# A change to a kernel

A Trainium2 kernel in raw Bass. Each change is traced through the code before it is run; then its result is given, and at the end why.

## The inputs

From the reference program:

~~~python
D_MODEL = 1024
BATCH = 1
SEQ = 1024
DEPTH = 1
DN_HEADS = 4
DN_DK = 128
DN_DV = 128
CONV_K = 4
CHUNK = 64
DSA_HEADS = 8
DSA_DH = 64
Q_RANK = 256
KV_RANK = 128
IDX_HEADS = 8
IDX_DIM = 64
TOPK_MAX = 256
Q_BLOCK = 128
NUM_BUCKETS = 32
MAX_DISTANCE = 128
MEM_LEN = 256
X_HEADS = 4
X_DH = D_MODEL // X_HEADS
D_FF = -(-8 * D_MODEL // (3 * 256)) * 256
EPS = 1e-6
DN_QK_W = DN_HEADS * DN_DK
DN_V_W = DN_HEADS * DN_DV
PROJ_SIZES = (DN_QK_W, DN_QK_W, DN_V_W, DN_V_W, DN_HEADS, DN_HEADS, Q_RANK, KV_RANK, IDX_DIM, IDX_HEADS)
PROJ_OUT = sum(PROJ_SIZES)
MIX_WIDTH = DN_V_W + DSA_HEADS * DSA_DH
DEPTH_2 = 2
D_MIX = D_MODEL
FOX_HEADS = 8
FOX_HEAD_DIM = 64
FOX_W = FOX_HEADS * FOX_HEAD_DIM
MLA_HEADS = 8
MLA_NOPE = 64
MLA_ROPE = 32
MLA_V = 64
MLA_W = MLA_HEADS * MLA_V
Q_LORA = 256
KV_LORA = 128
ROPE_THETA = 10000.0
IN_SIZES = (FOX_W, FOX_W, FOX_W, FOX_HEADS, FOX_W,
            Q_LORA, KV_LORA, MLA_ROPE, MLA_W)
_drawn_inputs = setup_inputs
def setup_inputs(seed=0):
    out = dict(first_inputs(seed))
    for name, value in second_inputs(seed + 1).items():
        if name != "x":
            out[name + "_2"] = value
    return out
def setup_inputs(seed=0):
    import zlib
    import numpy as np
    out = dict(_drawn_inputs(seed))
    spreads = {}
    factors = {'dn_norm_g': 6.552,
     'q_norm_g': 4.763,
     'kv_norm_g': 8.0,
     'kidx_ln_g': 4.658,
     'kidx_ln_b': 5.944,
     'g_xattn': 8.0,
     'g_mem': 8.0,
     'g_ffn': 4.178,
     'g_final': 3.095,
     'norm_g_2': 8.0,
     'b_ada_2': 5.47,
     'q_norm_g_2': 8.0,
     'w_uq_2': 2.744,
     'kv_norm_g_2': 8.0,
     'final_g_2': 2.782}
    for name, (base, spread) in spreads.items():
        noise = np.random.default_rng([zlib.crc32(name.encode()), seed]).standard_normal(out[name].shape)
        drawn = base * np.exp(spread * noise) if base else spread * noise
        out[name] = __import__('jax').numpy.asarray(drawn.astype(out[name].dtype))
    for name, factor in factors.items():
        out[name] = (out[name] * factor).astype(out[name].dtype)
    return out
~~~

## The kernel

This version passes the check below. Parts that the changes do not touch are left out, as marked.

~~~python
from contextlib import ExitStack, contextmanager
import numpy as np
import concourse.bass as bass
from concourse import mybir
F32 = mybir.dt.float32
F32R = mybir.dt.float32r
I32 = mybir.dt.int32
BF16 = mybir.dt.bfloat16
ALU = mybir.AluOpType
ACT = mybir.ActivationFunctionType
AX_X = mybir.AxisListType.X
ds = bass.ds
P = 128
BANK = 512
SEQ = 1024
D = 1024
KD = D // P
NT = SEQ // P
HALVES = SEQ // BANK
# ... lines 20 to 38 left out
CHUNK = 64
# ... lines 40 to 60 left out
def shape_constants():
# ... lines 62 to 64 left out
    out["c_ident"] = np.eye(P, dtype=f)
# ... lines 66 to 176 left out
        for at, n, src in pieces:
# ... lines 178 to 193 left out
    def multiply(self, pe, i, b, cols, out, hi, lo, kt=None, norm=None):
# ... lines 195 to 216 left out
def load_stage(nc, const, src, tiles, dst, small, row_sums):
    with stage(nc) as st:
        rows = [st.sb(f"rows{t}", [P, D]) for t in range(tiles)]
        tps = [st.ps(f"tps{s}", [P, KD, P]) for s in range(2)]
        unread = [st.sb(f"squares{s}", [P, D]) for s in range(2)]
        small_in, ident_in, row_in = st.sem("small_in"), st.sem("ident_in"), [st.sem(f"row_in{t}") for t in range(tiles)]
        squared, turned, copied = st.sem("squared"), st.sem("turned"), st.sem("copied")
        with nc.Block() as block:
# ... lines 225 to 231 left out
            def _(pe):
                pe.wait_ge(ident_in, 16)
                for t in range(tiles):
                    pe.wait_ge(row_in[t], 16)
                    wait(pe, copied, t - 1)
                    for k in range(KD):
                        last = nc.tensor.transpose(tps[t % 2][:, k, :], rows[t][:, k * P:(k + 1) * P], const["c_ident"][:, :])
                    last.then_inc(turned, 1)
            @block.scalar
            def _(act):
                for tile, at in small[1:]:
                    act.dma_start(tile, at).then_inc(small_in, 16)
                for t in range(tiles):
                    act.wait_ge(row_in[t], 16)
                    wait(act, squared, t - 1)
                    nc.scalar.activation(unread[t % 2][:, :], rows[t][:, :], ACT.Square, accum_out=row_sums[:, t:t + 1]).then_inc(squared, 1)
# ... lines 248 to 250 left out
                    dve.wait_ge(turned, t + 1)
                    nc.vector.tensor_copy(dst[:, :, t * P:(t + 1) * P], tps[t % 2][:, :, :]).then_inc(copied, 1)
# ... lines 253 to 258 stand in the diff
        self.nc, self.const, self.tiles, self.scale, self.groups, self.slots = nc, const, tiles, scale, groups, slots
        self.var, self.root, self.inv, self.fix = (st.sb(f"{n}_tok", [P, groups * tiles]) for n in ("var", "root", "inv", "fix"))
        self.sums, self.wide = psum or (st.ps("token_sums", [P, groups * tiles])[:, :], [st.ps(f"spread{s}", [P, tiles * P])[:, :] for s in range(self.slots)])
# ... lines 262 to 286 left out
    def pe_spread(self, pe, g=0):
        pe.wait_ge(self.step, self.STEPS)
        wait(pe, self.read, g - self.slots + 1)
        for t in range(self.tiles):
            at = g * self.tiles + t
            last = self.nc.tensor.matmul(self.wide[g % self.slots][:, t * P:(t + 1) * P], self.inv[:, at:at + 1].to_broadcast([P, P]), self.const["c_ident"][:, :],
                                         start=True, stop=True)
        last.then_inc(self.spread, 1)
class Normed:
    def __init__(self, st, nc, const, src, kt, n, gain, hi=None, lo=None, out=None, shift=None, scratch=None, psum=None, ssq=None, on_dve=False, row_sums=None):
        self.on_dve, self.ident = on_dve, const["c_ident"][:, :]
        self.nc, self.src, self.kt, self.gain, self.hi, self.lo, self.out, self.shift = nc, src, kt, gain, hi, lo, out, shift
# ... lines 299 to 307 left out
        return InverseRoot(st, nc, const, tiles, scale, 1, psum=psum)
# ... lines 309 to 328 left out
    def pe_sum(self, pe):
        if self.row_sums is not None:
            return
        if not self.summed:
            pe.wait_ge(self.added, self.kt)
# ... lines 334 to 342 stand in the diff
            dve.wait_ge(self.squared[k % 2], k // 2 + 1)
            if k == 0:
                v.tensor_copy(self.ssq, self.sq[0]).then_inc(self.added, 1)
# ... lines 346 to 380 left out
class NormedTwice(Normed):
    def __init__(self, st, nc, const, src, kt, n, gain, hi, lo, shift, scratch, ssq, first_gain, ssq_gained):
        super().__init__(st, nc, const, src, kt, n, gain, hi=hi, lo=lo, shift=shift, scratch=scratch, ssq=ssq)
        self.const, self.ssq_gained, self.first_gain, self.second_gain = const, ssq_gained, first_gain, gain
# ... lines 385 to 387 left out
        return InverseRoot(st, nc, const, tiles, scale, 1, groups=2, psum=psum)
# ... lines 389 to 402 left out
    def pe_first_spread(self, pe):
        n = self.ir.tiles
        pe.wait_ge(self.scaled, self.kt)
        for t in range(n):
            last = self.nc.tensor.matmul(self.ir.wide[0][:, t * P:(t + 1) * P], self.ir.inv[:, n + t:n + t + 1].to_broadcast([P, P]), self.ident, start=True, stop=True)
# ... lines 408 to 433 left out
def final_stage(nc, const, gain, x_T, ssq, out):
    with stage(nc) as st:
# ... lines 436 to 440 left out
        with nc.Block() as block:
            @block.tensor
            def _(pe):
                ir.pe_sum(pe, 0, ssq)
                for t in range(NT):
                    wait(pe, scaled[t % 2], t // 2)
                    for k in range(KD):
                        last = nc.tensor.transpose(tps[t % 2][:, k, :], x_T[:, k, t * P:(t + 1) * P], const["c_ident"][:, :])
# ... lines 449 to 472 left out
class MemoryNorm:
    def __init__(self, st, nc, const, src, gain, hi, lo, rows):
        self.nc, self.const, self.src = nc, const, src
# ... lines 476 to 484 left out
    def pe(self, pe, j):
        if j < 2:
            pe.wait_ge(self.row_in[j], 16)
            wait(pe, self.copied, j)
            for k in range(KD):
                last = self.nc.tensor.transpose(self.tps[:, k, :], self.rows[j][:, k * P:(k + 1) * P], self.const["c_ident"][:, :])
# ... lines 491 to 513 left out
def project_stage(nc, const, w, y_T, hi, lo, x_T, ssq, gate=None, saved=None, ahead=None):
    with stage(nc) as st:
        sw = SplitWeights(st, nc, KD, [1, 1], const["c_ones"], ahead=ahead)
        acc = [st.ps(f"acc{s}", [P, HALVES, BANK]) for s in range(2)]
# ... lines 518 to 520 left out
        with nc.Block() as block:
# ... lines 522 to 535 left out
            def _(act):
                for k in range(KD):
                    nc.scalar.activation(hi[:, k, :], y_T[:, k, :], ACT.Copy).then_inc(rounded, 1)
                for j in range(KD):
                    act.wait_ge(added[j % 2], j // 2 + 1)
# ... lines 541 to 552 stand in the diff
                    dve.wait_ge(rounded, k + 1)
                    nc.vector.tensor_tensor(lo[:, k, :], y_T[:, k, :], hi[:, k, :].bitcast(F32), ALU.subtract).then_inc(y_split.sem, 1)
                if saved is not None:
                    dve.wait_ge(x_back, 16)
                for j in range(KD):
                    dve.wait_ge(sw.used[j % 2], j // 2 + 1)
                    x_n, sums = x_T[:, j, :], acc[j % 2][:, :, :].rearrange("p h n -> p (h n)")
# ... lines 560 to 568 left out
        self.nc, self.ones, self.w, (self.hi, self.lo) = nc, const["c_ones"], w, ahead
# ... lines 570 to 581 left out
def ffn_stage(nc, const, w_gate, w_up, w_down, hi, lo, x_T, norm, dram, mods, y_T, turns_T, next_gain, ssq, ssq_gained):
    with stage(nc) as st:
# ... lines 584 to 590 left out
        p_g, p_u = st.ps("p_g", [P, HALVES, BANK]), st.ps("p_u", [P, HALVES, BANK])
# ... lines 592 to 629 left out
        def up_mm(pe, i, s):
            f = 2 * i + s
            wait(pe, product, HALVES * f)
            sw.multiply(pe, f, 1, P, [p_u[:, h, :] for h in range(HALVES)], halves_of(hi), halves_of(lo))
# ... lines 634 to 670 left out
        def product_of(dve, i, s):
# ... lines 672 to 675 left out
            for h in range(HALVES):
                cols = slice(h * BANK, (h + 1) * BANK)
                nc.vector.tensor_tensor(act_f[:, cols], act_g[:, cols], p_u[:, h, :], ALU.mult).then_inc(product, 1)
# ... lines 679 to 703 left out
        with nc.Block() as block:
# ... lines 705 to 734 left out
            def _(pe):
                norm.pe(pe, p_u[:, 0, :])
                gate_mm(pe, 0, 0)
                for i in both_ends(pe, n_pairs):
                    up_mm(pe, i, 0)
                    gate_mm(pe, i, 1)
                    up_mm(pe, i, 1)
# ... lines 742 to 748 stand in the diff
                norm.act(act)
                ada.act_row(act)
# ... lines 751 to 871 left out
class Softmax:
    def __init__(self, st, nc, const, heads, widths, dv, probs, probs_T, mask=None, sparse=None, grid=None, order=None, turned=False):
        self.nc, self.const, self.widths, self.dv, self.mask, self.sparse = nc, const, widths, dv, mask, sparse
# ... lines 875 to 878 left out
        self.S = [st.ps(f"S{s}", [P, HALVES, BANK]) for s in range(2)]
# ... lines 880 to 904 left out
    def pe(self, pe, i, score, value):
        nc, before, after = self.nc, self.steps.before, self.steps.after
        def scores(u):
            s, head, t, w = self.unit(u)
            wait(pe, self.scores_read[s], before(i, u))
            score(head, t, w, self.S[s]).then_inc(self.scores_ready[s], 1)
        def turn(u):
# ... lines 912 to 915 left out
            for k in range(w // P):
                last = nc.tensor.transpose(self.PT[:, k // 4, (k % 4) * P:(k % 4 + 1) * P],
                                           self.probs[u % self.depth][:, k * P:(k + 1) * P], self.const["c_ident"][:, :])
# ... lines 919 to 943 left out
    def dve(self, dve, i, out, far=None):
        nc, before, after = self.nc, self.steps.before, self.steps.after
        def maximum(u):
            s, head, t, w = self.unit(u)
            dve.wait_ge(self.scores_ready[s], after(i, u))
            src = self.S[s][:, :, :].rearrange("p h n -> p (h n)")[:, 0:w]
# ... lines 950 to 978 left out
        def invert(u):
# ... lines 980 to 985 left out
            nc.vector.tensor_scalar(self.diag[s][:, :], self.const["c_ident"][:, :], inv, None, ALU.mult).then_inc(self.diag_ready[s], 1)
# ... lines 987 to 1023 left out
    def act(self, act, i):
        nc, before, after = self.nc, self.steps.before, self.steps.after
        def exponential(u):
# ... lines 1027 to 1035 left out
            src = self.probs[u % self.depth] if self.sparse else self.S[s][:, :, :].rearrange("p h n -> p (h n)")
# ... lines 1037 to 1064 left out
def blocks_stage(nc, const, hi, lo, blocks, save=None, norm=None):
    with stage(nc) as st:
        norm = norm and Normed(st, nc, const, hi=hi, lo=lo, **norm)
        sw = SplitWeights(st, nc, KD, [len(b[1]) for b in blocks], const["c_ones"])
        acc = [st.ps(f"acc{s}", [P, HALVES, BANK]) for s in range(2)]
        copied, saved = st.two("copied"), st.sem("saved")
        copies = Slots([len(b[2]) for b in blocks])
        with nc.Block() as block:
# ... lines 1073 to 1088 left out
            def _(pe):
                if norm:
                    norm.pe(pe, acc[1][:, 0, :])
                for b, (cols, _, _) in enumerate(blocks):
                    wait(pe, copied[b % 2], copies.before(0, b))
                    sw.multiply(pe, 0, b, cols, [acc[b % 2][0:cols, h, :] for h in range(HALVES)], halves_of(hi), halves_of(lo),
                                norm=norm if b == 0 else None)
            @block.scalar
            def _(act):
                if norm:
                    norm.act(act)
                for b, (_, _, outs) in enumerate(blocks):
                    act.wait_ge(sw.used[b % 2], sw.steps.after(0, b))
                    for row, rows, dst in outs:
                        nc.scalar.activation(dst, acc[b % 2][row:row + rows, :, :].rearrange("p h n -> p (h n)"), ACT.Copy)\
# ... lines 1104 to 1108 left out
def gates_stage(nc, const, w, b_f, hi, lo, y_T, scratch, norm, key_rope, turns_T, save, first, fox_first):
    half, R, R_SWAPPED = ROPE // 2, slice(NOPE, QK), slice(QK, P)
    blocks = [C_FG + i * P for i in range(PAIRS)] + [C_MG + i * P for i in range(PAIRS)]
    with stage(nc) as st:
# ... lines 1113 to 1116 left out
        acc = [st.ps(f"acc{s}", [P, HALVES, BANK]) for s in range(2)]
        forget = Forget(st, nc, b_f, const, scratch, acc[0], sw.used[0])
# ... lines 1119 to 1121 left out
        with nc.Block() as block:
# ... lines 1123 to 1150 left out
            def _(pe):
                norm.pe(pe, acc[1][:, 0, :])
                for b in range(1 + len(blocks)):
# ... lines 1154 to 1160 left out
                    sw.multiply(pe, 0, b, P, [acc[b % 2][:, h, :] for h in range(HALVES)], halves_of(hi), halves_of(lo), norm=norm if b == 0 else None)
            @block.scalar
            def _(act):
                norm.act(act)
                forget.act(act)
                for b in range(1, 1 + len(blocks)):
                    act.wait_ge(sw.used[b % 2], sw.steps.after(0, b))
                    nc.scalar.activation(y_T[:, b - 1, :], flat(acc[b % 2][:, :, :]), ACT.Silu).then_inc(gated[b % 2], 1)
            @block.vector
            def _(dve):
# ... lines 1171 to 1173 left out
                v.tensor_tensor(key_rope[R, :], flat(acc[0][R, :, :]), turns_T[R, :], ALU.mult).then_inc(rotated, 1)
                v.tensor_tensor(turned[R, :], flat(acc[0][R_SWAPPED, :, :]), turns_T[R_SWAPPED, :], ALU.mult).then_inc(rotated, 1)
# ... lines 1176 to 1183 left out
class Forget:
    def __init__(self, st, nc, b_f, const, scratch, acc, used):
        self.nc, self.const, self.b_f, self.scratch, self.acc, self.used = nc, const, b_f, scratch, acc, used
# ... lines 1187 to 1195 left out
    def act(self, act):
# ... lines 1197 to 1199 left out
        own(nc.scalar.activation(z[:, :], self.acc[0:H8, :, :].rearrange("p h n -> p (h n)"), ACT.Identity, bias=self.bias[:, :]))
# ... lines 1201 to 1210 left out
    def __init__(self, st, nc, const, kt, pieces, slots=2, first=None):
# ... lines 1212 to 1214 left out
        self.hi = [first[0] if self.made and s == 0 else st.sb(f"w_hi{s}", [P, kt, P], F32R) for s in range(slots)]
# ... lines 1216 to 1226 left out
        for at, cols, src in pieces:
# ... lines 1228 to 1234 left out
        raw, hi, lo = (t[s][:, 0:kt, :].rearrange("p k n -> p (k n)") for t in (self.raw, self.hi, self.lo))
# ... lines 1236 to 1240 left out
    def multiply(self, pe, m, kt, out, hi, lo, tiles=None):
# ... lines 1242 to 1252 left out
class PairedHeads:
    def __init__(self, st, nc, const, x_T, mask=None, against=None, falling=False):
        self.nc, self.const, self.mask, self.against, self.falling = nc, const, mask, against, falling
        self.S = st.ps("S", [P, 2 * HALVES, BANK])
# ... lines 1257 to 1269 left out
    def scores_of(self, u):
        t = self.tile(u)
        if t < NT // 2:
            return self.S[:, 2 * (t % 2):2 * (t % 2) + 2, :]
        return self.S[:, :, :].rearrange("p (h c) n -> p h (c n)", h=2)
# ... lines 1275 to 1295 left out
    def pe_turn(self, pe, u, groups=None):
        t, before, ident = self.tile(u), self.turns_before(u), self.const["c_ident"][:, :]
# ... lines 1298 to 1300 left out
        for g in groups:
            wait(pe, self.turned_out, before + g - 1)
            for k in range(2 * g, min(2 * g + 2, t + 1)):
                for h in range(2):
                    at = (2 * (k % 2) + h) * P
                    last = self.nc.tensor.transpose(self.PT[(before + g) % 2][:, at:at + P], self.probs[u % 2][:, h, k * P:(k + 1) * P], ident)
            last.then_inc(self.turned, 1)
    def pe_turn_v(self, pe, i):
        before = self.v_turns_before(i)
        for g in range(2):
            wait(pe, self.turned_out, before + g - 1)
            for j in range(4):
                at = (4 * g + j) * P
                last = self.nc.tensor.transpose(self.PT[(before + g) % 2][:, j * P:(j + 1) * P], self.v_T[:, at:at + P], self.const["c_ident"][:, :])
            last.then_inc(self.turned, 1)
    def pe_values(self, pe, u):
        t, before = self.tile(u), self.turns_before(u)
# ... lines 1318 to 1329 left out
        t, before = self.tile(u), self.turns_before(u)
# ... lines 1331 to 1336 left out
        before = self.v_turns_before(i)
# ... lines 1338 to 1342 left out
        src, scale = (self.scores_of(u), 1.0) if self.against is None else (self.probs[s], -1.0)
# ... lines 1344 to 1379 left out
def fox_stage(nc, const, w, hi, lo, scratch, y_T, x_T, lat, lat_gain, lat_hi, lat_lo, first):
# ... lines 1381 to 1396 left out
    with stage(nc) as st:
        hb = HalfBlocks(st, nc, const, KD, [0] + [1] * (len(columns) - 1), first=first)
        decay, decay_in = st.sb("decay", [P, 2, SEQ]), st.two("decay_in")
        ph = PairedHeads(st, nc, const, x_T, const["c_causal"][:, :], lambda h, w: decay[:, h, 0:w])
        DECAY_PARTS = (slice(0, 2 * P), slice(2 * P, SEQ))
        decay_after = {2 * (PAIRS + 1) + PAIRS * i - 1: i + 1 for i in range(LAST)}
        def half_of(m):
            return ph.S[:, m % 4, :] if m < FIRST else ph.half[:, :]
# ... lines 1405 to 1432 left out
        def latent_spread(pe, n):
# ... lines 1434 to 1439 left out
            for t in range(NT // 2):
                at = g * NT + h * NT // 2 + t
                last = nc.tensor.matmul(ph.half[:, t * P:(t + 1) * P], l_inv[:, at:at + 1].to_broadcast([P, P]), const["c_ident"][:, :], start=True, stop=True)
# ... lines 1443 to 1486 left out
        with nc.Block() as block:
# ... lines 1488 to 1507 left out
            def _(pe):
# ... lines 1509 to 1511 left out
                for u in range(PAIRS * NT):
# ... lines 1513 to 1535 left out
                    if u > 0:
                        ph.pe_values(pe, u - 1)
                    if t == 0:
# ... lines 1539 to 1544 stand in the diff
                    act.wait_ge(hb.done, m + 1)
                    nc.scalar.activation(kept(m), half_of(m), ACT.Copy, scale=-DH ** -0.5 if columns[m // 2][0] == Q else 1.0).then_inc(hb.out, 1)
                for m in range(FIRST):
# ... lines 1548 to 1588 left out
def mla_stage(nc, const, dram, layer, q_hi, q_lo, kv_hi, kv_lo, key_rope, turns_T, y_T, x_T, next_w, ahead):
# ... lines 1590 to 1596 left out
    with stage(nc) as st:
        hb = HalfBlocks(st, nc, const, KQ, [2, 2, 6, 2] * PAIRS, slots=4)
        unmasked, unmasked_set = st.sb("unmasked", [P, SEQ]), st.sem("unmasked_set")
        ph = PairedHeads(st, nc, const, x_T, against=lambda h, w: unmasked[:, SEQ - w:SEQ], falling=True)
# ... lines 1601 to 1616 left out
        def half_of(m):
            return ph.S[:, m % 4, :] if m < HALVES_OF_PAIR else ph.half[:, :]
# ... lines 1619 to 1622 left out
        with nc.Block() as block:
# ... lines 1624 to 1629 left out
            def _(pool):
                for n in range(4 * PAIRS):
                    hb.split(pool, n, depth(n % 4))
# ... lines 1633 to 1638 stand in the diff
                    hb.multiply(pe, m, depth(b), half_of(m), *src)
                for m in range(HALVES_OF_PAIR):
                    wait(pe, hb.out, m - 3)
                    project(m)
                for u in range(PAIRS * NT):
# ... lines 1644 to 1656 left out
                        ph.pe_values(pe, u - 1)
                    if t == 0:
                        pe.wait_ge(hb.out, 8 * i + 8)
# ... lines 1660 to 1665 stand in the diff
                    i, b, part = m // 8, m // 2 % 4, slice(m % 2 * BANK, (m % 2 + 1) * BANK)
                    if b == BR:
                        return
# ... lines 1669 to 1713 left out
def latents_stage(nc, const, dram, norms, misc_T, key_T, head_w, db_da, bias_rows, qw):
    with stage(nc) as st:
# ... lines 1716 to 1719 left out
        back, norm_sums = st.ps("turned", [P, HALVES, BANK]), st.ps("norm_sums", [P, BANK])
# ... lines 1721 to 1723 left out
        p_rows = st.ps("p_rows", [P, BANK])
        norms = [Normed(st, nc, const, psum=(sums[:, 0:NT], st.ps(f"norm_wide{i}", [P, SEQ])[:, :]), **n) for i, (n, sums) in enumerate(zip(norms, (p_rows, norm_sums)))]
        table_in, looked_up, less, stored = st.sem("table_in"), st.sem("looked_up"), st.sem("less"), st.sem("stored")
# ... lines 1727 to 1731 left out
        with nc.Block() as block:
# ... lines 1733 to 1745 left out
            def _(pe):
                for s in range(2):
                    for t in range(half):
                        at = (half * s + t) * P
                        last = nc.tensor.transpose(tps[s][:, t * MISC:(t + 1) * MISC], misc_T[0:MISC, at:at + P], const["c_ident"][0:MISC, 0:MISC])
# ... lines 1751 to 1756 left out
                nc.tensor.matmul(p_rows[0:H8, 0:HANKEL], table[:, :], bucket[:, :], start=True, stop=True).then_inc(looked_up, 1)
                pe.wait_ge(normed, 14)
# ... lines 1759 to 1764 stand in the diff
                for n in norms:
                    n.dve_add(dve)
# ... lines 1767 to 1790 left out
                less_far(nc.vector.tensor_scalar(rows[:, :], p_rows[0:H8, 0:HANKEL], p_rows[0:H8, 0:1], None, ALU.subtract))
# ... lines 1792 to 1814 left out
def index_stage(nc, const, dram, q_hi, q_lo, key_T, head_w, mask, masks, hi, lo, y_T, v_T, gates, spare, qw):
# ... lines 1816 to 1823 left out
    with stage(nc) as st:
# ... lines 1825 to 1838 left out
        acc = [st.ps(f"proj{s}", [P, HALVES, BANK]) for s in range(2)]
        S = [st.ps(f"S{s}", [P, HALVES, BANK]) for s in range(2)]
        beside = S[1][:, HALVES - 1, BANK - 3 * NS:]
# ... lines 1842 to 1850 left out
        with nc.Block() as block:
# ... lines 1852 to 1864 left out
            def _(pe):
                def project(n):
                    wait(pe, q_ready, n - 1)
                    for k in range(KQ):
                        w_hi, w_lo = (t[:, k, n * P:(n + 1) * P] for t in qw[1:])
                        for w, q, end in ((w_hi, q_hi, False), (w_hi, q_lo, False), (w_lo, q_hi, k == KQ - 1)):
                            for h in range(HALVES):
                                last = nc.tensor.matmul(acc[n % 2][:, h, :], w, q[:, k, h * BANK:(h + 1) * BANK], start=(w is w_hi and q is q_hi and k == 0), stop=end)
# ... lines 1873 to 1876 left out
                for u, (n, t, at, w) in enumerate(units):
# ... lines 1878 to 1881 left out
                    for h in range(2):
                        rows = slice(h * IDX_DIM, (h + 1) * IDX_DIM)
                        last = nc.tensor.matmul(S[u % 2][:, h, 0:w], qi[n][rows, t * P:(t + 1) * P], key_T[rows, at:at + w], start=True, stop=True)
                        last.then_inc(scores_ready, 1)
                pe.wait_ge(q_ready, PAIRS)
                for i in peeled(pe, DN_HEADS):
                    for b in range(len(blocks)):
                        wait(pe, kept[b % 2], dw.steps.before(i, b))
                        dw.multiply(pe, i, b, P, [acc[b % 2][:, h, :] for h in range(HALVES)], halves_of(hi), halves_of(lo))
            @block.scalar
            def _(act):
                def keep(j):
                    i, b = j // len(blocks), j % len(blocks)
                    act.wait_ge(dw.used[b % 2], dw.steps.after(i, b))
                    nc.scalar.activation(blocks[b][1][:, i, :], flat(acc[b % 2]), blocks[b][2]).then_inc(kept[b % 2], 1)
                for u, (n, t, at, w) in enumerate(units):
                    if u % len(parts) == 0:
                        for m in ((0, 1) if n == 0 else (n + 1,) if n + 1 < PAIRS else ()):
                            act.wait_ge(q_used, m + 1)
                            nc.scalar.activation(qi[m], flat(acc[m % 2]), ACT.Copy).then_inc(q_ready, 1)
                    act.wait_ge(scores_ready, 2 * (u + 1))
                    wait(act, weighed, 2 * u - 5)
                    nc.scalar.activation(relu[u % 4][:, :, 0:w], S[u % 2][:, :, 0:w], ACT.Relu).then_inc(relu_done, 1)
                act.wait_ge(weighed, 2 * len(units))
                done = 0
                for r in range(BITS):
                    act.wait_ge(cand_set, r + 1)
                    for s, c in enumerate(ON_ACT):
                        if s > 1:
                            act.wait_ge(act_counted, len(ON_ACT) * r + s - 1)
                        nc.scalar.activation(flat(S[s % 2])[:, 0:width[c]], scores(tiles[c]), ACT.Sign, bias=cand[:, c:c + 1].bitcast(F32), accum_out=count[:, c:c + 1])\
# ... lines 1913 to 1917 left out
                for r in range(NS):
                    wait(act, chosen, r - 1)
                    nc.scalar.activation(flat(S[r % 2])[:, 0:width[r]], scores(tiles[r]), ACT.Sign, bias=level[:, r:r + 1], scale=sign[:, r:r + 1],
# ... lines 1921 to 1927 left out
            def _(dve):
# ... lines 1929 to 1999 left out
                for r, t in enumerate(tiles):
                    w, one = width[r], slice(r, r + 1)
                    dve.wait_ge(signed, r + 1)
                    side = flat(S[r % 2])[:, 0:w]
# ... lines 2004 to 2010 left out
def sparse_stage(nc, const, dram, q_hi, q_lo, c_T, c_tok, mask, spare, rows, out, delta_small):
# ... lines 2012 to 2014 left out
    with stage(nc) as st:
# ... lines 2016 to 2027 left out
        S = [st.ps(f"S{s}", [P, HALVES, BANK]) for s in range(2)]
        PT = [st.ps(f"PT{s}", [P, BANK]) for s in range(2)]
# ... lines 2030 to 2066 left out
        def bank_of(kind, i, k):
            n = number(kind, i, k)
            return aux[:, :] if n >= FRONT else (S[n // 2][:, n % 2, :] if n < 4 else PT[n - 4][:, :])
        with nc.Block() as block:
# ... lines 2071 to 2104 left out
            def _(pe):
                mm, ident = nc.tensor.matmul, const["c_ident"][:, :]
# ... lines 2107 to 2125 left out
                def turn_out(i, k):
# ... lines 2127 to 2129 left out
                    for u in range(first, first + GROUP):
                        at = unit(u)[2] // 2 * P
                        last = nc.tensor.transpose(aux[:, at:at + P], o_tok[:, u % (2 * GROUP), :], ident)
# ... lines 2133 to 2149 left out
                def scores(u):
# ... lines 2151 to 2155 left out
                    out_u, q = S[u % 2], q_abs[i % 2][head][:, t * P:(t + 1) * P]
# ... lines 2157 to 2265 left out
            def _(dve):
                v = nc.vector
                def to_grid_of(u):
                    w, s, one = unit(u)[3], u % 3, slice(u % 4, u % 4 + 1)
                    src, moved, part = flat(S[u % 2])[:, 0:w], probs[s][:, 0:w], grid[s][:, 0:w]
# ... lines 2271 to 2310 left out
def delta_inputs_stage(nc, const, raw, q_T, k_T, v_T, db_da, beta, decay, small, sparse_T, sparse_y):
# ... lines 2312 to 2316 left out
    with stage(nc) as st:
# ... lines 2318 to 2329 left out
        with nc.Block() as block:
            @block.gpsimd
            def _(pool):
                for h in range(ON_PE):
                    for back in range(CONV_K):
                        nc.gpsimd.tensor_tensor(diagonals[:, h, back, :], const["c_ident"][:, :], tap(V, h, back).to_broadcast([P, P]), ALU.mult).then_inc(diagonal_set, 1)
# ... lines 2336 to 2340 left out
            def _(pe):
# ... lines 2342 to 2374 left out
                for t in range(NT):
                    last = nc.tensor.transpose(ir.sums[:, t * N:(t + 1) * N], totals[:, t * P:(t + 1) * P], const["c_ident"][0:N, 0:N])
# ... lines 2377 to 2449 left out
def delta_stage(nc, const, dram, q_T, k_T, v_T, beta, decay):
    H = DN_HEADS
# ... lines 2452 to 2457 left out
    with stage(nc) as st:
        big = lambda n: st.sb(n, [P, H, P])
        both = lambda n: [big(f"{n}{s}") for s in range(2)]
# ... lines 2461 to 2470 left out
        F = [st.ps(f"F{b}", [P, H, P]) for b in range(4)]
        p_Y = [st.ps(f"p_Y{g}", [P, BANK // CHUNK, CHUNK]) for g in range(2)]
# ... lines 2473 to 2493 left out
        with nc.Block() as block:
# ... lines 2495 to 2540 left out
            def _(pe):
                ident, ones = const["c_ident"][:, :], const["c_ones"][:, :]
                mm, turn = nc.tensor.matmul, nc.tensor.transpose
                def sum_gates(n):
# ... lines 2545 to 2548 left out
                    mm(F[2][:, :, :].rearrange("p h n -> p (h n)"), ones, g_upper[:, :, :].rearrange("p h n -> p (h n)"), start=True, stop=True).then_inc(cum_done, 1)
                def key_products(n):
# ... lines 2551 to 2553 left out
                    for h in heads:
                        last = mm(F[3][:, h, :], chunk(k_T, h, n), chunk(k_T, h, n), start=True, stop=True)
                    last.then_inc(kk_done, 1)
                def turn_weighted(n):
# ... lines 2558 to 2561 left out
                    for h in heads:
                        last = turn(F[2][:, h, :], m_T[:, h, :], ident)
                    last.then_inc(m_turned, 1)
                def turn_matrix(n):
# ... lines 2566 to 2568 left out
                    for h in heads:
                        last = turn(F[2][:, h, :], a_mat[:, h, :], ident)
                    last.then_inc(a_turned, 1)
                def query_products(n):
# ... lines 2573 to 2575 left out
                    for h in heads:
                        last = mm(F[3][:, h, :], chunk(k_T, h, n), chunk(q_T, h, n), start=True, stop=True)
                    last.then_inc(qk_done, 1)
                def turn_keys(n):
# ... lines 2580 to 2582 left out
                    for h in heads:
                        last = turn(F[1][:, h, :], chunk(k_T, h, n), ident)
                    last.then_inc(k_turned, 1)
                def turn_values(n):
# ... lines 2587 to 2589 left out
                    for h in heads:
                        last = turn(F[0][:, h, :], chunk(v_T, h, n), ident)
                    last.then_inc(v_turned, 1)
                def solve_values(n):
# ... lines 2594 to 2598 left out
                    for h in heads:
                        mm(F[0][:, h, :], n_of(n, h), v_beta[n % 2][:, h, :], start=(h == 0), stop=False)
                def solve_keys(n):
# ... lines 2602 to 2604 left out
                    for h in heads:
                        last = mm(F[1][:, h, :], k_beta[n % 2][:, h, :], n_of(n, h), start=True, stop=True)
                    last.then_inc(w_done, 1)
                def take_state(n):
# ... lines 2609 to 2613 left out
                    for h in heads:
                        last = mm(F[0][:, h, :], w_T[:, h, :], state[:, h, :], start=False, stop=(h == H - 1))
                    last.then_inc(v_done, 1)
                def ask_state(n):
# ... lines 2618 to 2620 left out
                    for h in heads:
                        last = mm(F[1][:, h, :], state[:, h, :], q_dec[n % 2][:, h, :], start=(h == 0), stop=False)
                    last.then_inc(q_used, 1)
                def ask_chunk(n):
# ... lines 2625 to 2628 left out
                    for h in heads:
                        last = mm(F[1][:, h, :], v_new[:, h, :], qk_T[n % 2][:, h, :], start=False, stop=(h == H - 1))
                    last.then_inc(o_done, 1)
                def add_keys(n):
# ... lines 2633 to 2635 left out
                    for h in heads:
                        last = mm(F[0][:, h, :], k_dec[n % 2][:, h, :], v_new[:, h, :], start=True, stop=True)
                    last.then_inc(kv_done, 1)
                def below(n, level):
# ... lines 2640 to 2647 left out
                    for g in range(2):
                        if level > 1:
                            pe.wait_ge(doubled[g], STEPS * n + level - 1)
                        for h in heads[GROUPS[g]]:
                            if level < STEPS:
                                for q in SQUARES:
                                    last = mm(p_Y[g][q, h % 2, :], c_T[level - 1][q, h, :], T[s][q, h, :], start=True, stop=True)
                            else:
                                last = mm(p_Y[g][LOWER, h % 2, :], a_T[s][UPPER, h, CHUNK:], T[s][UPPER, h, :], start=True, stop=True)
                        last.then_inc(y_done[g], 1)
                        if level > 1:
                            for h in heads[GROUPS[g]]:
                                for q in SQUARES:
                                    dst = p_N[g][q, h % 2, :] if level < STEPS else p_whole[g][q, h % 2, q]
                                    last = mm(dst, T[s][q, h, :], ident[q, q], start=True, stop=True)
                            last.then_inc(t_turned[g], 1)
                def double(n, level):
# ... lines 2665 to 2667 left out
                    for g in range(2):
# ... lines 2669 to 2671 left out
                        for h in heads[GROUPS[g]]:
                            if level < STEPS:
                                for q in SQUARES:
                                    last = mm(p_T[g][q, h % 2, :], N[s][q, h, :], Y[q, h, :], start=True, stop=True)
# ... lines 2676 to 2684 stand in the diff
                    below(c, 1)
                    sum_gates(c + 1)
                    double(c, 1)
                    solve_values(c - 1)
                    below(c, 2)
# ... lines 2690 to 2699 stand in the diff
                    double(c, 4)
                    turn_matrix(c + 1)
                    add_keys(c - 1)
                    below(c, 5)
                    query_products(c + 1)
                    double(c, 5)
                    turn_keys(c + 1)
# ... lines 2707 to 2712 stand in the diff
                def copy_below(n, level):
                    if not inside(n):
                        return
                    for g in range(2):
                        act.wait_ge(y_done[g], STEPS * n + level)
                        if level < STEPS:
                            copy(halves(Y, g), p_Y[g][:, 0:H // 2, :]).then_inc(y_copied[g], 1)
                        else:
                            copy(Y[LOWER, GROUPS[g], :], p_Y[g][LOWER, 0:H // 2, :], -1.0).then_inc(y_copied[g], 1)
# ... lines 2722 to 2730 left out
                def exponentials(n):
# ... lines 2732 to 2737 left out
                    nc.scalar.activation(e_cum[:, :, :], F[2][:, :, :], ACT.Exp).then_inc(cum_exp, 1)
                def copy_matrix(n):
# ... lines 2740 to 2745 left out
                    copy(a_T[n % 2][UPPER, :, :], F[2][UPPER, :, :]).then_inc(a_copied, 1)
                    copy(a_T[n % 2][LOWER, :, 0:CHUNK], F[2][LOWER, :, LOWER]).then_inc(a_copied, 1)
                def copy_keys(n):
# ... lines 2749 to 2751 left out
                    copy(w_T[:, :, :], F[1][:, :, :], -1.0).then_inc(w_out, 1)
                def copy_values(n):
# ... lines 2754 to 2757 left out
                    copy(v_new[:, :, :], F[0][:, :, :]).then_inc(v_ready, 1)
                def copy_out(n):
# ... lines 2760 to 2762 left out
                    copy(q_T[:, :, n * P:(n + 1) * P], F[1][:, :, :]).then_inc(o_out, 1)
                act.wait_ge(cols_set, 2)
                nc.scalar.activation(flat(e_col), flat(neg_cum), ACT.Exp, scale=-1.0).then_inc(cols_exp, 1)
                nc.scalar.activation(flat(e_last), p_Y[0][:, 1, 0:NT * H], ACT.Exp).then_inc(cols_exp, 1)
# ... lines 2767 to 2780 left out
            def _(dve):
                v = nc.vector
                def mask_decays(n):
# ... lines 2784 to 2787 left out
                    v.tensor_tensor(d_T[:, :, :], F[2][:, :, :], tiled(causal_t[:, :], H), ALU.add).then_inc(masked, 1)
                def weigh(n):
# ... lines 2790 to 2794 left out
                    v.tensor_tensor(m_T[:, :, :], F[3][:, :, :], d_T[:, :, :], ALU.mult).then_inc(weighted, 1)
                def scale_matrix(n):
# ... lines 2797 to 2801 left out
                    v.tensor_tensor(a_mat[:, :, :], F[2][:, :, :], bcast(beta[:, n, :], P), ALU.mult).then_inc(a_done, 1)
# ... lines 2803 to 2812 left out
                def weigh_queries(n):
# ... lines 2814 to 2817 left out
                    v.tensor_tensor(qk_T[n % 2][:, :, :], F[3][:, :, :], d_T[:, :, :], ALU.mult).then_inc(qk_weighted, 1)
                def scale_keys(n):
# ... lines 2820 to 2824 left out
                    v.tensor_tensor(k_beta[n % 2][:, :, :], F[1][:, :, :], bcast(kb_scale[:, n, :], P), ALU.mult).then_inc(k_scaled, 1)
                    v.tensor_tensor(k_dec[n % 2][:, :, :], F[1][:, :, :], bcast(e_rem[:, n, :], P), ALU.mult).then_inc(k_scaled, 1)
                def scale_values(n):
# ... lines 2828 to 2830 left out
                    v.tensor_tensor(v_beta[n % 2][:, :, :], F[0][:, :, :], bcast(beta[:, n, :], P), ALU.mult).then_inc(v_scaled, 1)
                def move_state(n):
# ... lines 2833 to 2836 left out
                    for h in heads:
                        v.scalar_tensor_tensor(out=state[:, h, :], in0=state[:, h, :], scalar=e_last[:, n, h:h + 1], in1=F[0][:, h, :],
# ... lines 2839 to 2859 left out
                v.tensor_scalar(flat(neg_cum), p_Y[0][:, 0, 0:NT * H], -1.0, None, ALU.mult).then_inc(cols_set, 1)
                dve.wait_ge(cols_set, 1)
                v.tensor_tensor(flat(rem), p_Y[0][:, 1, 0:NT * H], flat(neg_cum), ALU.add).then_inc(cols_set, 1)
# ... lines 2863 to 2883 left out
def delta_project_stage(nc, const, dram, w, o_T, gates, y_T, hi_T, lo_T, x_T, ssq, saved, memory):
    HALF = KD // 2
    with stage(nc) as st:
        sparse_T = y_T[:, HALF:, :]
        hi, lo = ([t[:, k, :] for k in range(KD)] for t in (hi_T, lo_T))
        sw = SplitWeights(st, nc, KD, [1, 1], const["c_ones"])
        acc = [st.ps(f"acc{s}", [P, HALVES, BANK]) for s in range(2)]
# ... lines 2891 to 2893 left out
        ir = InverseRoot(st, nc, const, NT, 1.0 / DN_DK, 2, groups=HALF,
                         psum=(side.sums[:, 0:HALF * NT], [side.tps[:, :, :].rearrange("p k n -> p (k n)"), acc[1][:, :, :].rearrange("p h n -> p (h n)")]))
# ... lines 2896 to 2898 left out
        with nc.Block() as block:
# ... lines 2900 to 2934 left out
            def _(pe):
                w_hi, w_lo = sw.view(sw.hi[0], KD, P), sw.view(sw.lo[0], KD, P)
                part = lambda t, h: t[:, h * BANK:(h + 1) * BANK]
                def first_block(k, ready):
                    pe.wait_ge(ready, k % HALF + 1)
                    for a, t in ((w_hi, hi[k]), (w_hi, lo[k]), (w_lo, hi[k])):
                        for h in range(HALVES):
# ... lines 2942 to 2947 stand in the diff
                pe.wait_ge(sw.ready[0], 1)
                for h in range(0, HALF, 2):
# ... lines 2950 to 2956 left out
                side.pe(pe, 0)
                for p in range(1, KD):
                    wait(pe, added[p % 2], p // 2)
# ... lines 2960 to 2966 stand in the diff
                def rest(h):
                    dve.wait_ge(rounded, h + 1)
# ... lines 2969 to 2983 left out
                for p in range(KD):
# ... lines 2985 to 2987 left out
                    x_n, sums = x_T[:, column(p), :], acc[p % 2][:, :, :].rearrange("p h n -> p (h n)")
# ... lines 2989 to 2993 left out
def cross_stage(nc, const, w_q, w_kv, hi, lo, m_hi, m_lo, y_T, norm, next_w, ahead):
    KX = X_DH // P
    NM = MEM // P
    WIDE = 2 * P
# ... lines 2998 to 3002 left out
    with stage(nc) as st:
# ... lines 3004 to 3009 left out
        acc = [st.ps(f"acc{s}", [P, BANK]) for s in range(2)]
        S, PT, O, VT = st.ps("S", [P, 2, BANK]), st.ps("PT", [P, NM, WIDE]), st.ps("O", [P, KX, WIDE]), st.ps("VT", [P, BANK])
        norm = Normed(st, nc, const, hi=hi, lo=lo, psum=(VT[:, 0:NT], S[:, :, :].rearrange("p h n -> p (h n)")), on_dve=True, **norm)
# ... lines 3013 to 3031 left out
        with nc.Block() as block:
# ... lines 3033 to 3058 left out
            def _(pe):
                mm, ident = nc.tensor.matmul, const["c_ident"][:, :]
                def piece(p):
# ... lines 3062 to 3066 left out
                    for k in range(KD):
                        if b < Q0:
                            out, high, low = acc[p % 2][:, 0:MEM], m_hi[:, k, :], m_lo[:, k, :]
                        else:
                            cols = slice(h * BANK, (h + 1) * BANK)
                            out, high, low = acc[p % 2][:, :], hi[:, k, cols], lo[:, k, cols]
# ... lines 3073 to 3078 left out
                def turn_v(i):
                    pe.wait_ge(piece_out, PIECES * i + V1 + 1)
                    for m in range(NM):
                        for k in range(KX):
                            last = nc.tensor.transpose(VT[:, (m * KX + k) * P:(m * KX + k + 1) * P], v_x[:, k, m * P:(m + 1) * P], ident)
                    last.then_inc(v_turned, 1)
                def scores(u):
# ... lines 3086 to 3088 left out
                    for s in range(2):
                        for k in range(KX):
                            at = j * WIDE + s * P
                            last = mm(S[:, u % 2, s * MEM:(s + 1) * MEM], y_T[:, KX * i + k, at:at + P], k_x[i % 2][:, k, :], start=(k == 0), stop=(k == KX - 1))
                    last.then_inc(scored, 1)
                def turn(u):
                    pe.wait_ge(probs_ready, 2 * (u + 1))
                    wait(pe, copied, u)
                    for s in range(2):
                        for m in range(NM):
                            last = nc.tensor.transpose(PT[:, m, s * P:(s + 1) * P], probs[u % 3][:, s, m * P:(m + 1) * P], ident)
# ... lines 3100 to 3131 left out
            def _(act):
                copy = lambda dst, src, scale=1.0: nc.scalar.activation(dst, src, ACT.Copy, scale=scale)
                def keep(p):
                    i, b = divmod(p, PIECES)
                    act.wait_ge(piece_done, p + 1)
                    if b < V0:
                        ins = copy(k_x[i % 2][:, b, :], acc[p % 2][:, 0:MEM])
                    elif b < Q0:
                        wait(act, v_turned, i)
                        ins = copy(v_x[:, b - V0, :], acc[p % 2][:, 0:MEM])
                    else:
                        h = (b - Q0) // 2
                        ins = copy(y_T[:, KX * i + b % 2, h * BANK:(h + 1) * BANK], acc[p % 2][:, :], X_DH ** -0.5)
# ... lines 3145 to 3192 left out
            def _(dve):
                v = nc.vector
                def to_grid_of(u):
                    s, o = u % 3, u % 2
                    src, shift, part = S[:, o, :].rearrange("p (t n) -> p t n", t=2), probs[s][:, :, :], grid[s][:, :, :]
# ... lines 3198 to 3305 left out
def build(nc, dram, out):
    with ExitStack() as ctx:
        sb = lambda n, s, dt=F32: ctx.enter_context(nc.sbuf_tensor(n, s, dt))
        x_T, y_T = sb("x_T", [P, KD, SEQ]), sb("y_T", [P, KD, SEQ])
        const = {n: sb(n, [P, P]) for n in ("c_ident", "c_ones", "c_causal", "c_chunk")}
# ... lines 3311 to 3345 left out
~~~

## The check

Each version is built for the chip and then run in the instruction-level simulator with its race detector on. The run must end, and the outputs must be finite and agree with the reference within bounds. A version can fail by a data race, a semaphore race, a deadlock, NaN or inf, wrong values, a read of memory that it has not written, or a refusal by the build. The simulator fills memory that was never written with NaN and refuses most reads of bytes that still belong to an earlier tile.

## Change 1, to the kernel above

~~~diff
--- before.py
+++ after.py
@@ -253,6 +253,9 @@
 def keep_running(nc, n, out, stationary, moving):
     for _ in range(n):
         nc.tensor.matmul(out, stationary, moving, start=True, stop=True)
+def run_on(nc, const, n, out):
+    for _ in range(n):
+        nc.tensor.matmul(out, const["c_ident"][:, :], const["c_ident"][:, :], start=True, stop=True)
 class InverseRoot:
     STEPS = 5
     def __init__(self, st, nc, const, tiles, scale, slots, groups=1, psum=None):
@@ -334,9 +337,9 @@
         self.ir.pe_sum(pe, 0, self.ssq)
     def pe(self, pe, unread):
         self.pe_sum(pe)
-        keep_running(self.nc, 2, unread, self.ident, self.src[:, 0, 0:BANK])
+        keep_running(self.nc, 3, unread, self.ident, self.src[:, 0, 0:BANK])
         self.ir.pe_spread(pe)
-        keep_running(self.nc, 4, unread, self.ident, self.src[:, 0, 0:BANK])
+        keep_running(self.nc, 5, unread, self.ident, self.src[:, 0, 0:BANK])
     def dve_add(self, dve):
         v = self.nc.vector
         for k in range(0 if self.summed else self.kt):
@@ -541,12 +544,13 @@
                     squares.act(act, j // 2, j % 2)
             @block.tensor
             def _(pe):
+                run_on(nc, const, 10, acc[1][:, 0, 0:P])
                 for j in range(KD):
                     wait(pe, added[j % 2], j // 2)
                     sw.multiply(pe, j // 2, j % 2, P, [acc[j % 2][:, h, :] for h in range(HALVES)], halves_of(hi), halves_of(lo),
                                 norm=y_split if j == 0 else None)
                 pe.wait_ge(added[0], KD // 2)
-                keep_running(nc, 12, acc[0][:, 0, :], hi[:, 0, 0:P], hi[:, 0, 0:BANK])
+                keep_running(nc, 18, acc[0][:, 0, :], hi[:, 0, 0:P], hi[:, 0, 0:BANK])
             @block.vector
             def _(dve):
                 for k in range(KD):
@@ -742,7 +746,7 @@
                     if not isinstance(i, int) or i < n_pairs - 1:
                         gate_mm(pe, i + 1, 0)
                     down_mm(pe, i)
-                keep_running(nc, 20, p_u[:, 0, :], hi[:, 0, 0:P], hi[:, 0, 0:BANK])
+                keep_running(nc, 42, p_u[:, 0, :], hi[:, 0, 0:P], hi[:, 0, 0:BANK])
             @block.scalar
             def _(act):
                 ada.act(act)
@@ -1539,6 +1543,7 @@
                         ph.pe_turn_v(pe, i)
                 ph.pe_turn(pe, PAIRS * NT - 1)
                 ph.pe_values(pe, PAIRS * NT - 1)
+                run_on(nc, const, 5, ph.S[:, 3, 0:P])
             @block.scalar
             def _(act):
                 def keep(m):
@@ -1633,6 +1638,7 @@
                 next_block.pool(pool)
             @block.tensor
             def _(pe):
+                run_on(nc, const, 12, ph.S[:, 3, 0:P])
                 def project(m):
                     b = m // 2 % 4
                     src = (kv_hi, kv_lo) if b in (BK, BV) else (q_hi, q_lo)
@@ -1660,6 +1666,7 @@
                         ph.pe_turn_v(pe, i)
                 ph.pe_turn(pe, PAIRS * NT - 1)
                 ph.pe_values(pe, PAIRS * NT - 1)
+                run_on(nc, const, 5, ph.S[:, 3, 0:P])
             @block.scalar
             def _(act):
                 def keep(m):
@@ -1759,6 +1766,7 @@
                 for t in range(NT):
                     last = nc.tensor.transpose(back[0:IDX_DIM, t // half, (t % half) * P:(t % half + 1) * P], xc[:, t, :], const["c_ident"][:, :])
                 last.then_inc(returned, 1)
+                run_on(nc, const, 24, norm_sums[:, BANK - P:])
             @block.vector
             def _(dve):
                 own, copy = Own(dve, normed), Own(dve, copied)
@@ -2676,9 +2684,12 @@
                             else:
                                 last = mm(p_whole[g][UPPER, h % 2, LOWER], Y[LOWER, h, :], whole_N[s][LOWER, h, LOWER], start=True, stop=True)
                         last.then_inc(t_done[g], 1)
+                unread = F[1][:, 0, :]
+                run_on(nc, const, 18, unread)
                 pe.wait_ge(table_in, 80)
                 mm(p_Y[0][:, 0, 0:NT * H], upper[:, :], flat(decay), start=True, stop=True)
                 mm(p_Y[0][:, 1, 0:NT * H], ones, flat(decay), start=True, stop=True).then_inc(cols_summed, 1)
+                run_on(nc, const, 8, unread)
                 pe.wait_ge(cols_exp, 3)
                 pe.wait_ge(corner_set, 2)
                 for c in range(-1, NT + 1):
@@ -2690,10 +2701,14 @@
                     solve_keys(c - 1)
                     double(c, 2)
                     key_products(c + 1)
+                    if c < 0:
+                        run_on(nc, const, 8, unread)
                     below(c, 3)
                     take_state(c - 1)
                     double(c, 3)
                     turn_weighted(c + 1)
+                    if c < 0:
+                        run_on(nc, const, 3, unread)
                     ask_state(c - 1)
                     below(c, 4)
                     ask_chunk(c - 1)
@@ -2707,6 +2722,7 @@
                     below(c, 6)
                     turn_values(c + 1)
                     double(c, 6)
+                run_on(nc, const, 6, p_Y[0][:, 0:2, :].rearrange("p a n -> p (a n)"))
             @block.scalar
             def _(act):
                 copy = lambda dst, src, scale=1.0: nc.scalar.activation(dst, src, ACT.Copy, scale=scale)
@@ -2942,6 +2958,7 @@
                             last = nc.tensor.matmul(acc[0][:, h, :], a[:, k, :], part(t, h), start=(k == HALF and a is w_hi and t is hi[k]),
                                                     stop=(k == HALF - 1 and a is w_lo))
                     return last
+                run_on(nc, const, 5, acc[1][:, 0, 0:P])
                 for h in range(HALF):
                     pe.wait_ge(squared, h + 1)
                     ir.pe_sum(pe, h, squares.sq[h % 2])
@@ -2960,7 +2977,7 @@
                     sw.multiply(pe, p // 2, p % 2, P, [acc[p % 2][:, h, :] for h in range(HALVES)], lambda k, h: part(hi[k], h), lambda k, h: part(lo[k], h))
                     side.pe(pe, p)
                 pe.wait_ge(added[0], KD // 2)
-                keep_running(nc, 12, acc[0][:, 0, :], hi[0][:, 0:P], hi[0][:, 0:BANK])
+                keep_running(nc, 18, acc[0][:, 0, :], hi[0][:, 0:P], hi[0][:, 0:BANK])
             @block.vector
             def _(dve):
                 v = nc.vector
~~~

### Trace

1. The hunks in diff order:
   - `run_on` is new. It issues n fp32 matmuls, `c_ident` against `c_ident`, 128 columns, start and stop set, no increment.
   - `Normed.pe`: counts go 2 to 3 and 4 to 5, into `unread`.
   - `project_stage`: 10 into `acc[1][:, 0, 0:P]` at the start; the tail goes from 12 to 18 in `acc[0]` bank 0.
   - `ffn_stage`: the tail goes from 20 to 42 in `p_u` bank 0.
   - `fox_stage`: 5 at the tail into `ph.S` bank 3.
   - `mla_stage`: 12 at the head and 5 at the tail, `ph.S` bank 3.
   - `latents_stage`: 24 at the tail into `norm_sums[:, BANK - P:]`.
   - `delta_stage`: 18, 8, then 8 and 3 at c = -1, into `F[1][:, 0, :]`; 6 at the tail into `p_Y[0]` columns 0 to 127.
   - `delta_project_stage`: 5 into `acc[1]` bank 0 at the head; the tail goes from 12 to 18 in `acc[0]`.

2. Operands. Is each legal and written? `c_ident` is a [128, 128] F32 SBUF tensor in `build`'s own context, filled from `c_ident` in the constants. `load_stage` guards it by `pe.wait_ge(ident_in, 16)`, and the changed stages lie beyond loading. Every stage touched takes `const` as a parameter. Each `run_on` output is 128 fp32 columns, 512 bytes, inside one 2 KiB bank. `F[1][:, 0, :]` is 128 columns, `p_Y[0][:, 0:2, :]` is 2 × 64 = 128, and `norm_sums` columns 384 to 511 end at the bank edge. No SBUF or PSUM is allocated.

3. Semaphores. No added matmul increments, so every wait value keeps its meaning. Where `last.then_inc` stands nearby, it is attached before the added call. `returned` is incremented before the 24 matmuls. No wait is removed.

4. `Normed.pe`. The three matmuls before the spread and five after stand in the same places as the two and four, into the same bank, with the same sources. Could a consumer be writing `src[:, 0, 0:BANK]` or reading `unread` by the time of the fifth? The extra instruction has the same predecessors on PE as the fourth, and the next use of `acc[1]` is PE's own. Nothing printed gives another engine `acc[1]` before block 1 increments `sw.used[1]`, which follows these on the queue. The Trainium skill's tensor engine page says matmuls start and complete in program order, so the gap closes.

5. `project_stage` head. Who else touches `acc[1]`? The DVE reads `acc[j % 2]` after `sw.used[j % 2]`, first at j = 1, and the multiply of j = 1 is behind the ten matmuls on PE. That multiply opens its own group, so the junk is replaced. At the tail, `pe.wait_ge(added[0], KD // 2)` demands 4, the reads of j = 0, 2, 4, 6. The six additional writes come behind that wait. DVE may still read `acc[1]` for j = 7, a different pair of banks.

6. `ffn_stage` tail. The 22 additions are behind 20 identical ones. Once the first is safe from the last `product` reader, so is the 42nd, because no later reader of `p_u` is triggered by PE in this block. `hi` is only read.

7. `fox_stage` tail. The last unit is u = 31. If its tile is 7, `scores_of` returns all four banks of S, bank 3 included. Can the DVE still be reading them? `against` is given, so the exponential's source is `self.probs[s]`, which is made from S by the read of the scores. The final `ph.pe_turn(pe, 31)` transposes `self.probs[u % 2]`, finished probabilities, and `pe_values` consumes the turned copies. The exact waits of `pe_turn` are left out, but the data must exist before it is turned, and it exists only after S has been read. The five matmuls follow on PE.

8. `mla_stage`. At the head, `project(m)` for m = 0, 1, 2 uses banks 0 to 2, and m = 3 uses bank 3 behind the twelve. ACT's `keep(3)` waits for `hb.done` of 4, later still. At the tail with `falling=True`, the last units have tiles 1 and 0. Tile 1 uses banks 2 and 3, tile 0 banks 0 and 1. The turn of the tile 0 probabilities stands behind the score read of tile 0, and the engine that reads scores did tile 1 before it. Bank 3 is free.

9. `latents_stage`. `sums` of the second norm is `norm_sums[:, 0:NT]`, in the same bank as the new output. The PSUM page of the Trainium skill says a collision is by bank and quadrant, so disjoint columns do not excuse it. Can the DVE read columns 0 to 7 during the 24 matmuls? They are the last instructions on PE: `@block.vector` follows. So the second norm's spread was already issued, and `pe_spread` opens with `pe.wait_ge(self.step, self.STEPS)`, value 5, the end of the root computed from the sums. Later consumers use `norm_wide1`, other banks. `less_far` reads `p_rows`, also another. Lines 1716 to 1719 and 1721 to 1723 are left out, so another view of `norm_sums` cannot be excluded by sight; none is printed.

10. `delta_stage` preamble. 18 matmuls write `F[1]`, then the two table products write `p_Y[0]`, then 8 write `F[1]` while ACT and DVE read `p_Y[0]`. Different banks, no collision. At c = -1 the only live work is for chunk 0: `sum_gates(0)` uses `F[2]`, `key_products(0)` `F[3]`, `turn_weighted(0)` and `turn_matrix(0)` `F[2]`, `query_products(0)` `F[3]`, `turn_keys(0)` `F[1]`, `turn_values(0)` `F[0]`. `F[1]` is first used by `turn_keys(0)`, after both guarded calls. At c = 0 `if c < 0` is false, so `k_beta`, `w_T` and the state product in `F[1]` are untouched.

11. `delta_stage` tail. `p_Y[0]`'s last writer for a chunk is `below(7, 6)` at c = 7. ACT copies it and `double(7, 6)` needs Y. At c = 8 `solve_values(7)` and `solve_keys(7)` need `n_of(7, h)`, the finished inverse, copied after `t_done`. All readers of `p_Y[0]` and of views beside it precede that. The six matmuls come after `add_keys(7)`.

12. `delta_project_stage`. `acc[1]` is slot 1 of the spread; its first use is g = 1, by PE, later than the five matmuls. The tail waits `added[0]` at 4 as in step 5, and p = 6 has been read.

13. Weighing. No fault is found in printed lines. The riskiest access is the write of `norm_sums` columns 384 to 511 beside the sums, closed by `pe.wait_ge(self.step, self.STEPS)` ahead of it on PE. What remains uncertain is left-out lines that might alias that bank. The forecast is a pass.

Verdict before the run: it passes the check (chance of passing: 91 in 100).

### Result

The version passed the check. It also gave the right result on a Trainium2 chip.

## Why change 1 passed

A near version failed with a data race:

~~~text
PsumBankConflict: PSUM bank conflict (core 0): DVE READ(I-660p_rows) and the earlier PE WRITE(I-660p_rows) both use PSUM bank 3, partitions 0-31, and nothing orders them: the earlier instruction is PE instruction #329 and engine DVE is only synchronized with PE instructions through #313.
Prior Instruction I-785 :  PE Matmult out=[dt.float32@I-660p_rows_set+384:[[512, 128], [1, 128]]] in=[dt.float32@c_ident_set:[[128, 128], [1, 128]], dt.float32@c_ident_set:[[128, 128], [1, 128]]] start_tensor_calc=True stop_tensor_calc=True tile_size=(128, 128) tile_position=(0, 0) 
[cut]
~~~

From that version to this one:

~~~diff
--- before.py
+++ after.py
@@ -1767,5 +1767,5 @@
                     last = nc.tensor.transpose(back[0:IDX_DIM, t // half, (t % half) * P:(t % half + 1) * P], xc[:, t, :], const["c_ident"][:, :])
                 last.then_inc(returned, 1)
-                run_on(nc, const, 24, p_rows[:, BANK - P:])
+                run_on(nc, const, 24, norm_sums[:, BANK - P:])
             @block.vector
             def _(dve):
~~~

The change adds matmuls whose results nobody reads and which increment nothing. They are safe only if each target bank has no reader left unordered. The weakest place is the end of `latents_stage`'s PE block: `run_on(nc, const, 24, norm_sums[:, BANK - P:])` shares its bank with the second norm's `norm_sums[:, 0:NT]`. That norm's spread must already be on the PE queue, since the 24 matmuls end the block. `pe_spread` begins with `pe.wait_ge(self.step, self.STEPS)`, so the root made from those sums is finished first. The readers of the sums are in left-out lines.

The near version differs in one operand, `p_rows[:, BANK - P:]`. The message names a PE write at `p_rows` offset 384, a DVE read of `p_rows`, bank 3, partitions 0-31, and DVE synchronized only through PE #313 while the write is #329. The DVE instruction is not printed; likely it is the `less_far` subtraction, which reads `p_rows[0:H8, 0:HANKEL]`. The last printed wait on PE ahead of the filler is `pe.wait_ge(normed, 14)`, and nothing printed ties it to that read.

The deciding rule is in the PSUM skill page and the message: engines must be ordered per bank and quadrant, so writing only columns 384 to 511 does not excuse a read elsewhere in the bank. Moving the filler to `norm_sums` removes the pair.

The trace in hindsight. The forecast was right. Step 9 decided it: it treated disjoint columns as no excuse, placed the `less_far` read in `p_rows`, another bank, and tied the second norm's sums to the wait of 5 on `step`. Step 9 rested on left-out lines for the readers of `norm_sums` and any other view of it. Steps 4, 7, 8, 10 and 11 leaned in part on left-out waits or guards, such as those in `pe_turn` and in `solve_keys(c - 1)` at c = -1. The passing run settles, for the simulator, the doubt about another unordered user of that bank; the chip run gave the right result.

To carry over. When filler matmuls are added to a PE queue, list every other engine's reads and writes in the target's whole PSUM bank and quadrants; for each that comes before the filler find the wait or barrier ahead of the filler on PE that covers it, and for each that comes after it find the wait or barrier ahead of it on that engine that covers the filler, such as a wait on a later PE increment; unused columns of the bank do not help.
